# A change to a kernel

A Trainium2 kernel in raw Bass for eight cores. Each change is traced through the code before it is run; then its result is given, and at the end why.

## The inputs

From the reference program:

~~~python
D_MODEL = 1024
BATCH = 8
SEQ = 2048
DEPTH = 2
CHUNK = 64
PLE_DIM = 256
EPS = 1e-6
HG_HEADS = 4
HG_DK = 128
HG_DV = 128
HG_WIDTH = HG_HEADS * HG_DK
CONV_WIDTH = 512
CONV_K = 31
D_FF = 2816
FFN_CONV_K = 3
COL_Q = HG_WIDTH
COL_F = HG_WIDTH
COL_I = HG_HEADS * HG_DV
COL_OG = HG_HEADS * HG_DV
COL_GLU = 2 * CONV_WIDTH
COL_GATE = 2 * D_MODEL
SPLITS = tuple(int(v) for v in np.cumsum([COL_Q, COL_F, COL_I, COL_OG, COL_GLU, D_MODEL]))
IN_COLS = COL_Q + COL_F + COL_I + COL_OG + COL_GLU + COL_GATE
kernel_name = "hybrid_hgrn2_conformer_convffn_ple"
def setup_inputs(seed: int = 0) -> dict:
    key = jax.random.key(seed)
    ks = iter(jax.random.split(key, 32))
    nrm = lambda shape, scale: jax.random.normal(next(ks), shape, jnp.float32) * scale
    gain = lambda shape: 1.0 + nrm(shape, 0.01)
    return {
        "x": nrm((BATCH, SEQ, D_MODEL), 1.0),
        "p": nrm((DEPTH, BATCH, SEQ, PLE_DIM), 1.0),
        "g_mix": gain((DEPTH, D_MODEL)),
        "w_in": nrm((DEPTH, D_MODEL, IN_COLS), D_MODEL ** -0.5),
        "hg_lb_logits": nrm((DEPTH, HG_WIDTH), 0.5),
        "hg_norm_g": gain((DEPTH, HG_DV)),
        "w_br_a": nrm((DEPTH, HG_HEADS * HG_DV, D_MODEL), (HG_HEADS * HG_DV) ** -0.5),
        "b_glu": nrm((DEPTH, COL_GLU), 0.01),
        "conv_w": nrm((DEPTH, CONV_K, CONV_WIDTH), CONV_K ** -0.5),
        "conv_b": nrm((DEPTH, CONV_WIDTH), 0.01),
        "ln_g": gain((DEPTH, CONV_WIDTH)),
        "ln_b": nrm((DEPTH, CONV_WIDTH), 0.01),
        "w_br_b": nrm((DEPTH, CONV_WIDTH, D_MODEL), CONV_WIDTH ** -0.5),
        "w_out": nrm((DEPTH, D_MODEL, D_MODEL), D_MODEL ** -0.5),
        "g_ffn": gain((DEPTH, D_MODEL)),
        "w_up": nrm((DEPTH, D_MODEL, 2 * D_FF), D_MODEL ** -0.5),
        "ffn_conv_w": nrm((DEPTH, FFN_CONV_K, 2 * D_FF), FFN_CONV_K ** -0.5),
        "ffn_conv_b": nrm((DEPTH, 2 * D_FF), 0.01),
        "w_down": nrm((DEPTH, D_FF, D_MODEL), D_FF ** -0.5),
        "g_ple": gain((DEPTH, D_MODEL)),
        "w_ple_gate": nrm((DEPTH, D_MODEL, D_MODEL), D_MODEL ** -0.5),
        "w_ple_proj": nrm((DEPTH, PLE_DIM, D_MODEL), PLE_DIM ** -0.5),
        "g_final": gain((D_MODEL,)),
    }
~~~

## The kernel

This version passes the check below. Parts that the changes do not touch are left out, as marked.

~~~python
from contextlib import ExitStack
import numpy as np
import concourse.bass as bass
import concourse.mybir as mybir
from concourse.bass_utils import run_bass_kernel_spmd
F32 = mybir.dt.float32
BF16 = mybir.dt.bfloat16
AF = mybir.ActivationFunctionType
ALU = mybir.AluOpType
D = 1024
SEQ = 2048
T = 1024
NHALF = 2
DEPTH = 2
EPS = 1e-6
DFF = 2816
NCOL = 273
C_GMIX, C_GFFN, C_GPLE, C_GFIN, C_HGN, C_BGLU, C_FW, C_FB, C_LG0, C_LG1, C_CB, C_LNG, C_LNB = (
    0, 8, 16, 24, 32, 33, 41, 173, 217, 221, 225, 241, 257)
# ... lines 20 to 23 left out
NSLOT = 5
# ... lines 25 to 28 left out
    def tick(self, key, by=1):
        self.n += by
        assert not Sem.fixed or self.pos[key] == self.n, key
        self.pos[key] = self.n
        return by
    def at(self, key):
        return self.pos[key] if Sem.fixed else self.pos.get(key, 1)
class Counting:
    def matmul(self, *a, **k):
        return self
    transpose = activation = tensor_tensor = scalar_tensor_tensor = tensor_scalar = matmul
    tensor_copy = memset = reciprocal = tensor_tensor_scan = dma_start = wait_ge = then_inc = matmul
# ... lines 41 to 51 stand in the diff
        for nm in ["f", "q", "og"] + VCHUNK[i]:
# ... lines 53 to 75 stand in the diff
    (("wo", 0), 4096), (("wo", 1), 4096))]
LAYER += [("ffn", ("up", gv, g), 4096 if g < 5 else 2048) for g in range(6) for gv in range(2)]
# ... lines 78 to 84 stand in the diff
BPAIR = {k: (i + 1) % 3 for i, k in enumerate(BRANCH)}
BPAIR["ga", 0], BPAIR["ga", 1] = 3, 0
WPAIR = [(len(BRANCH) + 1 + oc) % 3 for oc in range(8)]
def build_nc():
    nc = bass.Bass("TRN2", target_bir_lowering=False)
    def din(name, shape):
        return nc.dram_tensor(name, list(shape), F32, kind="ExternalInput").ap()
# ... lines 92 to 100 left out
    with ExitStack() as es:
        def sb(name, shape, dt):
            return es.enter_context(nc.sbuf_tensor(name, shape, dt))
        sems = []
        def sem(name):
            sems.append(Sem(es.enter_context(nc.semaphore(name))))
# ... lines 107 to 110 left out
        ar = sb("arena", [128, ARENA // 2], BF16)
        cv_sb = sb("cv_sb", [128, DEPTH, NCOL], F32)
        cb_sb = sb("cb", [128, NCB], BF16)
        ones_sb = sb("ones", [128, 128], BF16)
        mask_sb = sb("mask", [128, 128], F32)
        smask_sb = sb("smask", [128, 512], F32)
        S32_sb = sb("S32", [128, 512], F32)
# ... lines 118 to 124 left out
        ident, bd, i4 = cb_sb[:, 0:128], cb_sb[:, 128:256], cb_sb[:, 256:288]
        ones, mask, smask, S32 = ones_sb[:], mask_sb[:], smask_sb[:], S32_sb[:]
# ... lines 127 to 130 left out
        def bank(b):
            return pss[b // 2][:, (b % 2) * 512:(b % 2 + 1) * 512]
        def pair(k):
            return pss[k][:, :]
        def A(off, n, dt=BF16):
            size = n * (4 if dt == F32 else 2)
            assert off % 4 == 0 and off + size <= ARENA, (off, n)
            v = ar[:, off // 2:(off + size) // 2]
            return v.bitcast(F32) if dt == F32 else v
        def cvc(l, c, n=1):
            return cv_sb[:, l, c:c + n]
        def sl(t):
            return slice(t * 512, (t + 1) * 512)
        def hs(hd):
            return slice(hd * 128, (hd + 1) * 128)
        def h3(ap):
            return ap.rearrange("p (h v) -> p h v", h=4)
# ... lines 148 to 155 left out
        sog = [A(c * 1024, 512) for c in range(8)]
        sogv = ar[:, 0:4096].rearrange("p (c h t) -> p c h t", c=8, h=4)
        CB = 24576
        QT = [A(CB + c * 3072, 512) for c in range(8)]
        KT = [A(CB + c * 3072 + 1024, 512) for c in range(8)]
        Vt = [A(CB + c * 3072 + 2048, 512) for c in range(8)]
        qkv = ar[:, CB // 2:CB // 2 + 12288].rearrange("p (c x h t) -> p c x h t", c=8, x=3, h=4)
        Kt = [A(16384 + i * 1024, 512) for i in range(2)]
        Sb = [A(18432 + i * 1024, 512) for i in range(2)]
        smT = [A(20480 + i * 1024, 512) for i in range(2)]
        Sp = [S32, A(22528, 512, F32)]
        osq = [A(49152 + i * 1024, 512) for i in range(2)]
        osd = [A(51200, 512, F32), A(77824, 512, F32)]
        ot = [A(53248 + i * 2048, 512, F32) for i in range(2)]
# ... lines 170 to 176 stand in the diff
        z32 = [A(8192 + g * 1024, 256, F32) for g in range(16)]
        z4 = [A(8192 + i * 4096, T, F32).rearrange("p (g f) -> p g f", g=4) for i in range(4)]
        zb = [A(61440 + g * 512, 256) for g in range(16)]
        zb4 = [A(61440 + i * 1024, 512).rearrange("p (g f) -> p g f", g=2) for i in range(8)]
        zsq = [uf[:, g, 8:264] for g in range(16)]
        mt, vt = A(78080, 256, F32), A(73728, 256, F32)
        ucf = ar[:, 65536 // 2:65536 // 2 + 4096].rearrange("p (g f) -> p g f", g=16)
        ucs4 = ar[:, 8192 // 2:8192 // 2 + 4096].rearrange("p (c f) -> p c f", c=4)
        ucs = ar[:, 8192 // 2:8192 // 2 + 4096].rearrange("p (c q f) -> p c q f", c=4, q=4)
        t2 = [A(o, T, F32) for o in (65536, 69632, 73728, 57344, 61440, 24576, 28672, 32768)]
# ... lines 187 to 195 left out
        hh = [[h_sb[:, kc, sl(t)] for t in range(2)] for kc in range(8)]
# ... lines 197 to 200 left out
        W = {}
# ... lines 202 to 209 left out
        w_used = {}
        def wview(key, k, n, off=0):
            return ws_sb[:, W[key] % NSLOT, off:off + k * n].rearrange("p (k n) -> p k n", k=k)
        def w_in(key):
            s_ = s_slot[W[key] % NSLOT]
            return s_.h, s_.at(key)
        s_cv, s_mask, s_ident = sem("cv"), sem("mask"), sem("ident")
# ... lines 217 to 222 left out
        s_gate, s_tanh, s_siluq, s_siluo, s_vt, s_kg = (
            sem("gate"), sem("tanh"), sem("siluq"), sem("siluo"), sem("vt"), sem("kg"))
        s_ln, s_scan, s_mid, s_emc, s_sub, s_expb, s_expa, s_elc, s_qt, s_kt = (
            sem("ln"), sem("scan"), sem("mid"), sem("emc"), sem("sub"), sem("expb"), sem("expa"), sem("elc"), sem("qt"), sem("kt"))
        s_smz, s_s0, s_tr, s_ktok, s_sc, s_smt, s_kv, s_kva, s_st, s_sb = (
            sem("smz"), sem("s0"), sem("tr"), sem("ktok"), sem("sc"), sem("smt"), sem("kv"), sem("kva"), sem("st"), sem("sb"))
        s_o, s_osq, s_ot, s_ss, s_osl, s_osd, s_sog = (
            sem("o"), sem("osq"), sem("ot"), sem("ss"), sem("osl"), sem("osd"), sem("sog"))
        s_kvm, s_wtap = sem("kvm"), sem("wtap")
        s_glub, s_glua, s_sg, s_uh, s_u, s_halo, s_tap, s_conv, s_z32 = (
            sem("glub"), sem("glua"), sem("sg"), sem("uh"), sem("u"), sem("halo"), sem("tap"), sem("conv"), sem("z32"))
        s_uout, s_fold, s_vout, s_unf = ([sem("%s%d" % (n, i)) for i in range(2)] for n in ("uout", "fold", "vout", "unf"))
        s_zb, s_zsq, s_lnm, s_lnq, s_mt, s_mt2, s_var, s_vln, s_vt2, s_cen, s_nrm, s_ucf = (
            sem("zb"), sem("zsq"), sem("lnm"), sem("lnq"), sem("mt"), sem("mt2"), sem("var"), sem("vln"), sem("vinv"), sem("cen"), sem("nrm"), sem("ucf"))
        s_ga, s_bra, s_gb, s_brb, s_sa, s_sbg, s_t1, s_t2, s_y = (
            sem("ga"), sem("bra"), sem("gb"), sem("brb"), sem("sa"), sem("sbg"), sem("t1"), sem("t2"), sem("y"))
# ... lines 239 to 243 left out
        emptied = {}
        def last(b):
            s, key = emptied.get(b, (s_const, "ones"))
            return s.h, s.at(key)
# ... lines 248 to 274 left out
        def group(e, out, pairs):
            for i, (w_, r_) in enumerate(pairs):
                ins = e.matmul(out, w_, r_, start=i == 0, stop=i == len(pairs) - 1)
            return ins
# ... lines 279 to 305 left out
        def pe_gate(e, st, n):
# ... lines 307 to 319 left out
            for c in VCHUNK[n]:
                b = GBANK[n, c]
                if c == 0:
                    e.wait_ge(*w_in(key))
                e.wait_ge(*last(b))
                group(e, bank(b), [(hh[kc][c // 4][:, hs(c % 4)], wview(key, 8, 512)[:, kc, :]) for kc in range(8)]).then_inc(
# ... lines 326 to 384 stand in the diff
            if cc % 2 == 0:
                e.wait_ge(*w_in(key))
            for i, (s_, free) in enumerate(((s_glub, s_sg), (s_glua, s_u))):
                wv = wview(key, 8, 128, (cc % 2) * 2048 + i * 1024)
                for t in range(2):
                    b = (cc * 4 + i * 2 + t) % 6
                    e.wait_ge(*last(b))
                    for kc in range(8):
                        if cc == 0 and i == 0:
                            e.wait_ge(s_h.h, s_h.at((st, t, kc)))
                        ins = e.matmul(bank(b), wv[:, kc, :], hh[kc][t], start=kc == 0, stop=kc == 7)
# ... lines 396 to 410 left out
        def pe_stat(e, st):
            e.wait_ge(*last(7))
            for i in range(8):
                e.wait_ge(s_zb.h, s_zb.at((st, i)))
                for g in (2 * i, 2 * i + 1):
                    ins = e.matmul(bank(7)[:, 0:256], bd, zb[g], start=g == 0, stop=g == 15)
            ins.then_inc(s_lnm.h, s_lnm.tick(st))
            e.wait_ge(*last(6))
# ... lines 419 to 456 stand in the diff
            e.wait_ge(*last(2 * k))
            e.wait_ge(*last(2 * k + 1))
            if what == "ga":
                key = (l, hf, what, oc // 4)
                if oc % 4 == 0:
                    e.wait_ge(*w_in(key))
                wv = wview(key, 8, 512)
                for t in range(2):
                    ins = group(e, bank(2 * k + t), [(wv[:, kc, hs(oc % 4)], hh[kc][t]) for kc in range(8)])
                s_, free = s_ga, s_sa
# ... lines 467 to 478 left out
        def pe_mixer(e, st):
            l, kind, hf = st
# ... lines 481 to 487 left out
                    pe_conv(e, st, g)
                pe_gate(e, st, i)
# ... lines 490 to 500 stand in the diff
                    for kc in range(oc % 4 * 2, oc % 4 * 2 + 2):
                        pe_norm_part(e, (0, "mix", 1), oc // 4, kc)
            def wo(oc, ks):
                p = WPAIR[oc]
                key = (l, hf, "wo", oc // 4)
                wv = wview(key, 8, 512)
# ... lines 507 to 646 left out
        def act_gate1(e, st, n):
            hd, t = n // 2, n % 2
            Aa, Fq, B, C = tmp[n % 2]
            cs = slice(t * 4, (t + 1) * 4)
            e.wait_ge(s_gate.h, s_gate.at((st, n, "f")))
            if n >= 2:
                e.wait_ge(s_kt.h, s_kt.at((st, n - 2)))
            e.activation(out=Aa, in_=bank(GBANK[n, "f"]), func=AF.Tanh, scale=0.5).then_inc(s_tanh.h, s_tanh.tick((st, n)))
            e.wait_ge(s_gate.h, s_gate.at((st, n, "q")))
# ... lines 656 to 699 stand in the diff
                if cc:
                    e.wait_ge(s_u.h, s_u.at((st, cc - 1, t)))
                e.activation(out=sgt[t], in_=bank((cc * 4 + t) % 6), func=AF.Sigmoid, bias=cvc(st[0], C_BGLU + 4 + cc)).then_inc(
                    s_sg.h, s_sg.tick((st, cc, t)))
        def act_conv(e, st, i):
            l = st[0]
            e.wait_ge(s_conv.h, s_conv.at((st, 2 * i + 1)))
            for g in (2 * i, 2 * i + 1):
                src = bank(5 + i % 3)[:, g % 2 * 256:g % 2 * 256 + 256]
                e.activation(out=z32[g], in_=src, func=AF.Identity, bias=cvc(l, C_CB + g)).then_inc(s_z32.h, s_z32.tick((st, g)))
                if g % 4 == 0 and st[2] == 0:
                    e.wait_ge(s_halo.h, s_halo.at((st, "out", g // 4)))
                e.activation(out=zsq[g], in_=src, func=AF.Square, bias=cvc(l, C_CB + g)).then_inc(s_zsq.h, s_zsq.tick((st, g)))
        def act_lnorm(e, st, i):
            l = st[0]
            e.wait_ge(s_nrm.h, s_nrm.at((st, i)))
# ... lines 716 to 733 stand in the diff
                e.wait_ge(s_y.h, s_y.at((st, oc - 2)))
            else:
                e.wait_ge(s_o.h, s_o.at((st, 7)))
            e.activation(out=sga[oc % 2], in_=pair(BPAIR["ga", oc]), func=AF.Tanh, scale=0.5).then_inc(s_sa.h, s_sa.tick((st, oc)))
        def act_mixer(e, st):
            l, kind, hf = st
            for cc in range(4):
# ... lines 741 to 770 stand in the diff
                if first:
                    for kc in range(oc % 4 * 2, oc % 4 * 2 + 2):
                        act_norm_square(e, (0, "mix", 1), oc // 4, kc)
            if first:
# ... lines 775 to 778 left out
        def act_ffn(e, st):
            l, kind, hf = st
# ... lines 781 to 870 left out
        def dve_gate1(e, st, n):
            l = st[0]
            hd = n // 2
            Aa, Fq, B, C = tmp[n % 2]
            e.wait_ge(s_tanh.h, s_tanh.at((st, n)))
            e.tensor_scalar(out=Aa, in0=Aa, scalar1=lbs_sb[:, l, 0, hd:hd + 1], scalar2=lbs_sb[:, l, 1, hd:hd + 1],
                            op0=ALU.mult, op1=ALU.add).then_inc(s_kg.h, s_kg.tick((st, n)))
# ... lines 878 to 884 stand in the diff
            e.wait_ge(s_ln.h, s_ln.at((st, n)))
            e.tensor_tensor_scan(out=C, data0=smask, data1=B, initial=0.0, op0=ALU.mult, op1=ALU.add).then_inc(s_scan.h, s_scan.tick((st, n)))
            e.wait_ge(s_scan.h, s_scan.at((st, n)))
            e.tensor_copy(out=m3[:, hd, cs], in_=C[:, 63::128]).then_inc(s_mid.h, s_mid.tick((st, n)))
# ... lines 889 to 940 stand in the diff
                e.wait_ge(s_ident.h, s_ident.at(0))
            e.tensor_tensor(out=tap[g].rearrange("p (k c) -> p k c", c=32), in0=i4.unsqueeze(1).to_broadcast([128, 36, 32]),
                            in1=wtap_sb[:, g * 36:g * 36 + 36].unsqueeze(2).to_broadcast([128, 36, 32]),
                            op=ALU.mult).then_inc(s_tap.h, s_tap.tick((st, g)))
        def dve_glu(e, st, cc):
            l, kind, hf = st
# ... lines 947 to 965 left out
        def dve_conv(e, st, i):
            if st[2] == 0 and i % 2 == 0:
                g = 2 * i
                e.wait_ge(s_fold[g // 8].h, s_fold[g // 8].at((st, 3)))
                e.tensor_copy(out=halo_sb[:, g:g + 4, :], in_=uf[:, g:g + 4, 256:264]).then_inc(s_halo.h, s_halo.tick((st, "out", g // 4)))
            if i % 4 == 0:
                e.wait_ge(s_uout[i // 4].h, s_uout[i // 4].at(st))
            e.wait_ge(s_z32.h, s_z32.at((st, 2 * i + 1)))
            e.tensor_copy(out=zb4[i], in_=z4[i // 2][:, i % 2 * 2:i % 2 * 2 + 2, :]).then_inc(s_zb.h, s_zb.tick((st, i)))
        def dve_lnorm(e, st, i):
            mb, vb = (v.unsqueeze(1).to_broadcast([128, 4, 256]) for v in (mt, vt))
            e.tensor_tensor(out=z4[i], in0=z4[i], in1=mb, op=ALU.subtract).then_inc(s_cen.h, s_cen.tick((st, i)))
            e.wait_ge(s_cen.h, s_cen.at((st, i)))
# ... lines 979 to 1000 stand in the diff
            e.tensor_tensor(out=vt, in0=mt, in1=mt, op=ALU.mult).then_inc(s_mt2.h, s_mt2.tick(st))
# ... lines 1002 to 1024 stand in the diff
                e.scalar_tensor_tensor(out=sga[oc % 2], in0=sga[oc % 2], scalar=1.0, in1=pair(BPAIR["bra", oc]), op0=ALU.add,
                                       op1=ALU.mult).then_inc(s_t1.h, s_t1.tick((st, oc)))
                e.wait_ge(s_t1.h, s_t1.at((st, oc)))
                e.wait_ge(s_t2.h, s_t2.at((st, oc, 1)))
                e.tensor_tensor(out=y[oc], in0=sga[oc % 2], in1=t2[oc], op=ALU.add).then_inc(s_y.h, s_y.tick((st, oc)))
# ... lines 1030 to 1238 left out
        for c0, nm in ((C_CB, "conv_b"), (C_LNG, "ln_g"), (C_LNB, "ln_b")):
# ... lines 1240 to 1263 left out
        for i, (kind, name, n) in enumerate(LAYER):
# ... lines 1265 to 1294 left out
    key = DEPTH
    if key not in _NC_CACHE:
# ... lines 1297 to 1314 left out
~~~

## The check

Each version is built for the chip and then run in the instruction-level simulator with its race detector on. The run must end, and the outputs must be finite and agree with the reference within bounds. A version can fail by a data race, a semaphore race, a deadlock, NaN or inf, wrong values, a read of memory that it has not written, or a refusal by the build. The simulator fills memory that was never written with NaN and refuses most reads of bytes that still belong to an earlier tile. The race detector takes semaphore waits and drains, with what follows from them, as order. Queue order serves between TensorE's matmuls and transposes, except in the row-tile case below; on another engine it does not order a compute instruction's write after an earlier compute instruction's read, whatever the distance. It also counts as data races, when nothing orders them, two engines on one PSUM bank and 32-partition quadrant, reads included; two matmuls from different row tiles of one tiling mode into one bank and quadrant; and two Pool instructions in which different Q7 cores both read or both write the same 16 partitions, the cores being counted from each operand's start partition. A wait on an engine's compute instruction covers its earlier compute instructions. Most reads of SBUF or PSUM bytes last written under another tensor's name are refused, padding included.

## Change 1, to the kernel above

~~~diff
--- before.py
+++ after.py
@@ -41,11 +41,6 @@
 SCALE = {"early": [[], [0, 1, 2], [3, 4, 5], [6, 7], [8, 9], [10, 11], [12, 13], [14, 15]],
          "late": [[], [], [0, 1], [2, 3, 4], [5, 6, 7], [8, 9, 10], [11, 12, 13], [14, 15]]}
 VCHUNK = [[], [], [0], [1], [2], [3], [4, 5], [6, 7]]
-REC = [("keys", 0), ("outer", 0)]
-for _c in range(8):
-    REC += [("keys", _c + 1), ("rows", _c), ("outer", _c + 1)]
-    if _c % 2:
-        REC += [("scale", _c - 1), ("scale", _c)]
 def gate_banks():
     out, n = {}, 0
     for i in range(8):
@@ -53,23 +48,25 @@
             out[i, nm] = n % 6
             n += 1
     return out
-def fill_order():
-    fill, ring, bank = [], 0, {}
-    for oc in range(8):
-        for nm in ("gb", "brb"):
-            for t in range(2):
-                bank[nm, oc, t] = 5 + ring % 3
-                ring += 1
-                fill += [(nm, oc, t, h) for h in range(2 if nm == "gb" else 1)]
-    for oc in range(2):
-        fill += [("ga", oc, t, h) for t in range(2) for h in range(2)]
-    out, done, first = [], 0, 11
-    for i, f in enumerate(fill):
-        out.append(f)
-        while done * (len(fill) - first) < (i + 1 - first) * len(REC):
-            out.append(REC[done])
-            done += 1
-    return out + REC[done:], bank
+def rec_order():
+    out = [("gb", 0, 0), ("gb", 0, 1), ("keys", 0), ("brb", 0, 0), ("outer", 0), ("brb", 0, 1), ("keys", 1),
+           ("t2", 0, 0), ("t2", 0, 1)]
+    for c in range(8):
+        oc = c + 1
+        if c == 7:
+            out += [("ga", 0), ("rows", 7), ("ga", 1), ("sums", 7), ("osq", 7), ("root", 6), ("root", 7),
+                    ("ot", 7), ("sog", 6), ("sog", 7)]
+        elif c % 2 == 0:
+            more = c < 6
+            out += [("rows", c), ("gb", oc, 0), ("outer", c + 1), ("gb", oc, 1)] + [("keys", c + 2)] * more + [("brb", oc, 0), ("brb", oc, 1)]
+            out += [("sums", c), ("osq", c), ("tanh", oc, 0), ("tanh", oc, 1)] + [("ktok", c + 2), ("sb", c + 2)] * more
+            out += [("ot", c), ("state", c + 1)] + [("sog", c - 1)] * (c > 0) + [("smt", c + 2)] * more + [("t2", oc, 0), ("t2", oc, 1)]
+        else:
+            more = c < 6
+            out += [("gb", oc, 0), ("rows", c), ("gb", oc, 1), ("outer", c + 1)] + [("keys", c + 2)] * more + [("brb", oc, 0), ("brb", oc, 1)]
+            out += [("sums", c), ("tanh", oc, 0), ("osq", c), ("tanh", oc, 1), ("root", c - 1)] + [("ktok", c + 2), ("sb", c + 2)] * more
+            out += [("root", c), ("ot", c), ("state", c + 1)] + [("smt", c + 2)] * more + [("t2", oc, 0), ("sog", c - 1), ("t2", oc, 1)]
+    return out
 LAYER = [("mix", k, n) for k, n in (
     (("glu", 0), 4096), (("glu", 1), 4096), (("h", 0), 3072), (("h", 1), 3072), (("v",), 4096), (("h", 2), 3072), (("h", 3), 3072),
     (("gb", 0), 4096), (("brb",), 4096), (("gb", 1), 4096), (("ga", 0), 4096), (("bra",), 4096), (("ga", 1), 4096),
@@ -78,7 +75,8 @@
 LAYER += [("ffn", ("wd", cb, kh), 2816) for cb in range(4) for kh in range(2)]
 LAYER += [("ple", ("pg", 0), 4096), ("ple", ("pp",), 2048), ("ple", ("pg", 1), 4096)]
 GBANK = gate_banks()
-FILL, FBANK = fill_order()
+ORDER = rec_order()
+FBANK = {k: 5 + i % 3 for i, k in enumerate(k for k in ORDER if k[0] in ("gb", "brb"))}
 BRANCH = [("bra", 0), ("bra", 1)]
 for _c in range(2, 8):
     BRANCH += [("ga", _c), ("bra", _c)]
@@ -170,7 +168,7 @@
         tmp = [[A(49152 + (s * 4 + i) * 2048, 512, F32) for i in range(4)] for s in range(2)]
         elc3, emc3, m3 = (h3(hsm_sb[:, i, :]) for i in range(3))
         sgt = [A(i * 2048, 512, F32) for i in range(2)]
-        tap = [A(24576 + g * 2304, 1152) for g in range(16)]
+        tap = [A((43008 if g < 8 else 24576) + g % 8 * 2304, 1152) for g in range(16)]
         u = [A(61440 + cc * 2048, T).rearrange("p (q f) -> p q f", q=4) for cc in range(4)]
         u4 = ar[:, 61440 // 2:61440 // 2 + 4096].rearrange("p (c f) -> p c f", c=4)
         uf = ar[:, 69632 // 2:69632 // 2 + 16 * 264].rearrange("p (g f) -> p g f", g=16)
@@ -326,59 +324,56 @@
                     s_gate.h, s_gate.tick((st, "v", c)))
                 emptied[b] = s_vt, (st, c)
                 w_used[key] = s_gate, (st, "v", c)
-        def pe_rec(e, st, what, c):
-            if c == 8:
-                return
-            if what == "keys":
-                if c == 0:
-                    e.wait_ge(*last(0))
-                    e.wait_ge(s_kt.h, s_kt.at((st, 6)))
-                    e.wait_ge(s_ident.h, s_ident.at(0))
-                elif c == 4:
-                    e.wait_ge(s_kt.h, s_kt.at((st, 7)))
-                if c > 0:
-                    e.wait_ge(s_ktok.h, s_ktok.at((st, c - 1)))
-                p_tr = bank(0).bitcast(BF16)
-                for hd in range(4):
-                    ins = e.transpose(p_tr[:, hs(hd)], KT[c][:, hs(hd)], ident)
-                ins.then_inc(s_tr.h, s_tr.tick((st, c)))
-                if c == 0:
-                    e.wait_ge(*last(1))
-                else:
-                    e.wait_ge(s_smt.h, s_smt.at((st, c - 1)))
-                for hd in range(4):
-                    b0 = hd * 128
-                    e.matmul(bank(1)[:, b0 + 64:b0 + 128], KT[c][:, b0:b0 + 128], QT[c][:, b0 + 64:b0 + 128], start=True, stop=True)
-                    ins = e.matmul(bank(1)[0:64, b0:b0 + 64], KT[c][:, b0:b0 + 64], QT[c][:, b0:b0 + 64], start=True, stop=True)
-                ins.then_inc(s_sc.h, s_sc.tick((st, c)))
-                emptied[0], emptied[1] = (s_ktok, (st, c)), (s_smt, (st, c))
-            elif what == "outer":
-                if c == 0:
-                    e.wait_ge(*last(2))
-                else:
-                    e.wait_ge(s_kva.h, s_kva.at((st, c - 1)))
-                e.wait_ge(s_ktok.h, s_ktok.at((st, c)))
-                for hd in range(4):
-                    ins = e.matmul(bank(2)[:, hs(hd)], Kt[c % 2][:, hs(hd)], Vt[c][:, hs(hd)], start=True, stop=True)
-                ins.then_inc(s_kv.h, s_kv.tick((st, c)))
-                emptied[2] = s_kva, (st, c)
-            elif what == "rows":
-                if c == 0:
-                    e.wait_ge(*last(3))
-                else:
-                    e.wait_ge(s_ot.h, s_ot.at((st, c - 1)))
-                e.wait_ge(s_smt.h, s_smt.at((st, c)))
-                e.wait_ge(s_sb.h, s_sb.at((st, c)))
-                for hd in range(4):
-                    e.matmul(bank(3)[:, hs(hd)], Vt[c][:, hs(hd)], smT[c % 2][:, hs(hd)], start=True, stop=False)
-                    ins = e.matmul(bank(3)[:, hs(hd)], Sb[c % 2][:, hs(hd)], QT[c][:, hs(hd)], start=False, stop=True)
-                ins.then_inc(s_o.h, s_o.tick((st, c)))
-                emptied[3] = s_ot, (st, c)
+        def pe_keys(e, st, c):
+            if c == 0:
+                e.wait_ge(*last(0))
+                e.wait_ge(s_kt.h, s_kt.at((st, 6)))
+                e.wait_ge(s_ident.h, s_ident.at(0))
+            elif c == 4:
+                e.wait_ge(s_kt.h, s_kt.at((st, 7)))
+            if c > 0:
+                e.wait_ge(s_ktok.h, s_ktok.at((st, c - 1)))
+            p_tr = bank(0).bitcast(BF16)
+            for hd in range(4):
+                ins = e.transpose(p_tr[:, hs(hd)], KT[c][:, hs(hd)], ident)
+            ins.then_inc(s_tr.h, s_tr.tick((st, c)))
+            if c == 0:
+                e.wait_ge(*last(1))
             else:
-                e.wait_ge(*last(4))
-                e.wait_ge(s_osq.h, s_osq.at((st, c)))
-                e.matmul(bank(4), ones, osq[c % 2], start=True, stop=True).then_inc(s_ss.h, s_ss.tick((st, c)))
-                emptied[4] = s_osl, (st, c)
+                e.wait_ge(s_smt.h, s_smt.at((st, c - 1)))
+            for hd in range(4):
+                b0 = hd * 128
+                e.matmul(bank(1)[:, b0 + 64:b0 + 128], KT[c][:, b0:b0 + 128], QT[c][:, b0 + 64:b0 + 128], start=True, stop=True)
+                ins = e.matmul(bank(1)[0:64, b0:b0 + 64], KT[c][:, b0:b0 + 64], QT[c][:, b0:b0 + 64], start=True, stop=True)
+            ins.then_inc(s_sc.h, s_sc.tick((st, c)))
+            emptied[0], emptied[1] = (s_ktok, (st, c)), (s_smt, (st, c))
+        def pe_outer(e, st, c):
+            if c == 0:
+                e.wait_ge(*last(2))
+            else:
+                e.wait_ge(s_kva.h, s_kva.at((st, c - 1)))
+            e.wait_ge(s_ktok.h, s_ktok.at((st, c)))
+            for hd in range(4):
+                ins = e.matmul(bank(2)[:, hs(hd)], Kt[c % 2][:, hs(hd)], Vt[c][:, hs(hd)], start=True, stop=True)
+            ins.then_inc(s_kv.h, s_kv.tick((st, c)))
+            emptied[2] = s_kva, (st, c)
+        def pe_rows(e, st, c):
+            if c == 0:
+                e.wait_ge(*last(3))
+            else:
+                e.wait_ge(s_ot.h, s_ot.at((st, c - 1)))
+            e.wait_ge(s_smt.h, s_smt.at((st, c)))
+            e.wait_ge(s_sb.h, s_sb.at((st, c)))
+            for hd in range(4):
+                e.matmul(bank(3)[:, hs(hd)], Vt[c][:, hs(hd)], smT[c % 2][:, hs(hd)], start=True, stop=False)
+                ins = e.matmul(bank(3)[:, hs(hd)], Sb[c % 2][:, hs(hd)], QT[c][:, hs(hd)], start=False, stop=True)
+            ins.then_inc(s_o.h, s_o.tick((st, c)))
+            emptied[3] = s_ot, (st, c)
+        def pe_ss(e, st, c):
+            e.wait_ge(*last(4))
+            e.wait_ge(s_osq.h, s_osq.at((st, c)))
+            e.matmul(bank(4), ones, osq[c % 2], start=True, stop=True).then_inc(s_ss.h, s_ss.tick((st, c)))
+            emptied[4] = s_osl, (st, c)
         def pe_glu(e, st, cc):
             l, kind, hf = st
             key = (l, hf, "glu", cc // 2)
@@ -419,38 +414,29 @@
             e.wait_ge(s_zsq.h, s_zsq.at((st, 15)))
             group(e, bank(6)[:, 0:256], [(bd, zsq[g]) for g in range(16)]).then_inc(s_lnq.h, s_lnq.tick(st))
             emptied[7], emptied[6] = (s_mt, st), (s_var, st)
-        def pe_fill(e, st, what, oc, t, h):
-            l, kind, hf = st
-            if what == "brb":
-                key, b = (l, hf, "brb"), FBANK["brb", oc, t]
-                e.wait_ge(*last(b))
-                if oc == 0 and t == 0:
-                    e.wait_ge(*w_in(key))
-                    for i in range(2):
-                        e.wait_ge(s_unf[i].h, s_unf[i].at(st))
-                wv = wview(key, 4, 1024)
-                group(e, bank(b), [(wv[:, kc, oc * 128:oc * 128 + 128], ucs[:, kc, :, t * 128:t * 128 + 128]) for kc in range(4)]).then_inc(
-                    s_brb.h, s_brb.tick((st, oc, t)))
-                emptied[b] = s_t2, (st, oc, t)
-                w_used[key] = s_brb, (st, oc, t)
-                return
-            key = (l, hf, what, oc // 4)
-            b = FBANK["gb", oc, t] if what == "gb" else 2 * BPAIR["ga", oc] + t
-            if h == 0:
-                if oc % 4 == 0 and t == 0:
-                    e.wait_ge(*w_in(key))
-                e.wait_ge(*last(b))
+        def pe_brb(e, st, oc, t):
+            l, kind, hf = st
+            key, b = (l, hf, "brb"), FBANK["brb", oc, t]
+            e.wait_ge(*last(b))
+            if oc == 0 and t == 0:
+                e.wait_ge(*w_in(key))
+                for i in range(2):
+                    e.wait_ge(s_unf[i].h, s_unf[i].at(st))
+            wv = wview(key, 4, 1024)
+            group(e, bank(b), [(wv[:, kc, oc * 128:oc * 128 + 128], ucs[:, kc, :, t * 128:t * 128 + 128]) for kc in range(4)]).then_inc(
+                s_brb.h, s_brb.tick((st, oc, t)))
+            emptied[b] = s_t2, (st, oc, t)
+            w_used[key] = s_brb, (st, oc, t)
+        def pe_gb(e, st, oc, t):
+            l, kind, hf = st
+            key, b = (l, hf, "gb", oc // 4), FBANK["gb", oc, t]
+            if oc % 4 == 0 and t == 0:
+                e.wait_ge(*w_in(key))
+            e.wait_ge(*last(b))
             wv = wview(key, 8, 512)
-            for kc in range(h * 4, h * 4 + 4):
-                ins = e.matmul(bank(b), wv[:, kc, hs(oc % 4)], hh[kc][t], start=kc == 0, stop=kc == 7)
-            if h and what == "gb":
-                ins.then_inc(s_gb.h, s_gb.tick((st, oc, t)))
-                emptied[b] = s_sbg, (st, oc, t)
-                w_used[key] = s_gb, (st, oc, t)
-            elif h and t:
-                ins.then_inc(s_ga.h, s_ga.tick((st, oc)))
-                emptied[b - 1] = emptied[b] = s_sa, (st, oc)
-                w_used[key] = s_ga, (st, oc)
+            group(e, bank(b), [(wv[:, kc, hs(oc % 4)], hh[kc][t]) for kc in range(8)]).then_inc(s_gb.h, s_gb.tick((st, oc, t)))
+            emptied[b] = s_sbg, (st, oc, t)
+            w_used[key] = s_gb, (st, oc, t)
         def pe_branch(e, st, what, oc):
             l, kind, hf = st
             k = BPAIR[what, oc]
@@ -490,11 +476,21 @@
             pe_stat(e, st)
             for n in range(2, 8):
                 pe_gate(e, st, n)
-            for what, *a in FILL:
-                if what in ("gb", "brb", "ga"):
-                    pe_fill(e, st, what, *a)
-                else:
-                    pe_rec(e, st, what, *a)
+            for what, *a in ORDER:
+                if what == "keys":
+                    pe_keys(e, st, *a)
+                elif what == "outer":
+                    pe_outer(e, st, *a)
+                elif what == "rows":
+                    pe_rows(e, st, *a)
+                elif what == "sums":
+                    pe_ss(e, st, *a)
+                elif what == "gb":
+                    pe_gb(e, st, *a)
+                elif what == "brb":
+                    pe_brb(e, st, *a)
+                elif what == "ga":
+                    pe_branch(e, st, "ga", *a)
             for what, oc in BRANCH:
                 pe_branch(e, st, what, oc)
                 if what == "bra" and st == (0, "mix", 0):
@@ -656,44 +652,45 @@
             e.activation(out=Fq, in_=bank(GBANK[n, "q"]), func=AF.Silu).then_inc(s_siluq.h, s_siluq.tick((st, n)))
             e.wait_ge(s_gate.h, s_gate.at((st, n, "og")))
             e.activation(out=sogv[:, cs, hd, :], in_=four(bank(GBANK[n, "og"])), func=AF.Silu).then_inc(s_siluo.h, s_siluo.tick((st, n)))
-        def act_gate2(e, st, n):
+        def act_log(e, st, n):
+            Aa, Fq, B, C = tmp[n % 2]
+            e.wait_ge(s_kg.h, s_kg.at((st, n)))
+            e.activation(out=B, in_=Aa, func=AF.Ln, scale=-1.0, bias=1.0).then_inc(s_ln.h, s_ln.tick((st, n)))
+        def act_decay(e, st, n):
             hd, t = n // 2, n % 2
             Aa, Fq, B, C = tmp[n % 2]
             cs = slice(t * 4, (t + 1) * 4)
-            e.wait_ge(s_kg.h, s_kg.at((st, n)))
-            e.activation(out=B, in_=Aa, func=AF.Ln, scale=-1.0, bias=1.0).then_inc(s_ln.h, s_ln.tick((st, n)))
             e.wait_ge(s_mid.h, s_mid.at((st, n)))
             e.activation(out=emc3[:, hd, cs], in_=m3[:, hd, cs], func=AF.Exp).then_inc(s_emc.h, s_emc.tick((st, n)))
             e.wait_ge(s_sub.h, s_sub.at((st, n)))
             e.activation(out=B, in_=C, func=AF.Exp).then_inc(s_expb.h, s_expb.tick((st, n)))
             e.wait_ge(s_expb.h, s_expb.at((st, n)))
             e.activation(out=C, in_=C, func=AF.Exp, scale=-1.0).then_inc(s_expa.h, s_expa.tick((st, n)))
-        def act_rec(e, st, what, c):
-            if what == "keys" and c < 8:
-                if c == 0:
-                    e.wait_ge(s_s0.h, s_s0.at(st))
-                    e.activation(out=Sb[0], in_=S32, func=AF.Copy).then_inc(s_sb.h, s_sb.tick((st, 0)))
-                e.wait_ge(s_tr.h, s_tr.at((st, c)))
-                if c >= 2:
-                    e.wait_ge(s_kv.h, s_kv.at((st, c - 2)))
-                e.activation(out=Kt[c % 2], in_=bank(0).bitcast(BF16)[:, 0:512], func=AF.Copy).then_inc(s_ktok.h, s_ktok.tick((st, c)))
-            elif what == "outer" and c < 7:
-                e.wait_ge(s_st.h, s_st.at((st, c)))
-                if c >= 1:
-                    e.wait_ge(s_o.h, s_o.at((st, c - 1)))
-                e.activation(out=Sb[(c + 1) % 2], in_=Sp[(c + 1) % 2], func=AF.Copy).then_inc(s_sb.h, s_sb.tick((st, c + 1)))
-            elif what == "rows":
-                e.wait_ge(s_o.h, s_o.at((st, c)))
-                if c >= 2:
-                    e.wait_ge(s_ss.h, s_ss.at((st, c - 2)))
-                e.activation(out=osq[c % 2], in_=bank(3), func=AF.Square).then_inc(s_osq.h, s_osq.tick((st, c)))
-            elif what == "scale":
-                e.wait_ge(s_ss.h, s_ss.at((st, c)))
-                if c >= 2:
-                    e.wait_ge(s_sog.h, s_sog.at((st, c - 2)))
-                e.activation(out=osd[c % 2], in_=bank(4), func=AF.Ln, bias=EPS, scale=1.0 / 128).then_inc(s_osl.h, s_osl.tick((st, c)))
-                e.wait_ge(s_osl.h, s_osl.at((st, c)))
-                e.activation(out=osd[c % 2], in_=osd[c % 2], func=AF.Exp, scale=-0.5).then_inc(s_osd.h, s_osd.tick((st, c)))
+        def act_ktok(e, st, c):
+            e.wait_ge(s_tr.h, s_tr.at((st, c)))
+            if c >= 2:
+                e.wait_ge(s_kv.h, s_kv.at((st, c - 2)))
+            e.activation(out=Kt[c % 2], in_=bank(0).bitcast(BF16)[:, 0:512], func=AF.Copy).then_inc(s_ktok.h, s_ktok.tick((st, c)))
+        def act_sb(e, st, c):
+            if c == 0:
+                e.wait_ge(s_s0.h, s_s0.at(st))
+            else:
+                e.wait_ge(s_st.h, s_st.at((st, c - 1)))
+            if c >= 2:
+                e.wait_ge(s_o.h, s_o.at((st, c - 2)))
+            e.activation(out=Sb[c % 2], in_=Sp[c % 2], func=AF.Copy).then_inc(s_sb.h, s_sb.tick((st, c)))
+        def act_osq(e, st, c):
+            e.wait_ge(s_o.h, s_o.at((st, c)))
+            if c >= 2:
+                e.wait_ge(s_ss.h, s_ss.at((st, c - 2)))
+            e.activation(out=osq[c % 2], in_=bank(3), func=AF.Square).then_inc(s_osq.h, s_osq.tick((st, c)))
+        def act_osd(e, st, c):
+            e.wait_ge(s_ss.h, s_ss.at((st, c)))
+            if c >= 2:
+                e.wait_ge(s_sog.h, s_sog.at((st, c - 2)))
+            e.activation(out=osd[c % 2], in_=bank(4), func=AF.Ln, bias=EPS, scale=1.0 / 128).then_inc(s_osl.h, s_osl.tick((st, c)))
+            e.wait_ge(s_osl.h, s_osl.at((st, c)))
+            e.activation(out=osd[c % 2], in_=osd[c % 2], func=AF.Exp, scale=-0.5).then_inc(s_osd.h, s_osd.tick((st, c)))
         def act_glu(e, st, cc):
             for t in range(2):
                 e.wait_ge(s_glub.h, s_glub.at((st, cc, t)))
@@ -716,18 +713,17 @@
             for g in range(4 * i, 4 * i + 4):
                 e.activation(out=ucf[:, g, :], in_=z32[g], func=AF.Silu, bias=cvc(l, C_LNB + g), scale=cvc(l, C_LNG + g)).then_inc(
                     s_ucf.h, s_ucf.tick((st, g)))
-        def act_fill(e, st, what, oc, t, h):
-            if what == "gb" and h:
-                e.wait_ge(s_gb.h, s_gb.at((st, oc, t)))
-                if oc == 0 and t == 0:
-                    for i in range(2):
-                        e.wait_ge(s_vout[i].h, s_vout[i].at((st, 3)))
-                elif oc == 3:
-                    e.wait_ge(s_kt.h, s_kt.at((st, 7)))
-                elif oc >= 5:
-                    e.wait_ge(s_o.h, s_o.at((st, oc - 4)))
-                e.activation(out=t2[oc][:, sl(t)], in_=bank(FBANK["gb", oc, t]), func=AF.Tanh, scale=0.5).then_inc(
-                    s_sbg.h, s_sbg.tick((st, oc, t)))
+        def act_sgb(e, st, oc, t):
+            e.wait_ge(s_gb.h, s_gb.at((st, oc, t)))
+            if oc == 0 and t == 0:
+                for i in range(2):
+                    e.wait_ge(s_vout[i].h, s_vout[i].at((st, 3)))
+            elif oc == 3:
+                e.wait_ge(s_kt.h, s_kt.at((st, 7)))
+            elif oc >= 5:
+                e.wait_ge(s_o.h, s_o.at((st, oc - 4)))
+            e.activation(out=t2[oc][:, sl(t)], in_=bank(FBANK["gb", oc, t]), func=AF.Tanh, scale=0.5).then_inc(
+                s_sbg.h, s_sbg.tick((st, oc, t)))
         def act_sga(e, st, oc):
             e.wait_ge(s_ga.h, s_ga.at((st, oc)))
             if oc >= 2:
@@ -741,30 +737,56 @@
                 act_glu(e, st, cc)
                 if cc == 0 and before(st):
                     act_root(e, before(st))
-            for i in range(8):
+            for i in range(4):
                 act_conv(e, st, i)
             act_gate1(e, st, 0)
+            act_conv(e, st, 4)
+            act_log(e, st, 0)
+            act_conv(e, st, 5)
+            act_decay(e, st, 0)
+            act_conv(e, st, 6)
+            act_conv(e, st, 7)
             act_gate1(e, st, 1)
             e.wait_ge(s_lnm.h, s_lnm.at(st))
             e.activation(out=mt, in_=bank(7)[:, 0:256], func=AF.Identity, scale=1.0 / 512).then_inc(s_mt.h, s_mt.tick(st))
-            act_gate2(e, st, 0)
+            act_gate1(e, st, 2)
+            act_log(e, st, 1)
+            act_log(e, st, 2)
             e.wait_ge(s_var.h, s_var.at(st))
             e.activation(out=vt, in_=vt, func=AF.Ln, bias=EPS).then_inc(s_vln.h, s_vln.tick(st))
             e.wait_ge(s_vln.h, s_vln.at(st))
             e.activation(out=vt, in_=vt, func=AF.Exp, scale=-0.5).then_inc(s_vt2.h, s_vt2.tick(st))
-            act_gate2(e, st, 1)
-            for n in (2, 4, 6):
-                for m in (n, n + 1):
-                    act_gate1(e, st, m)
-                    if m < 6:
-                        act_lnorm(e, st, m - 2)
-                act_gate2(e, st, n)
-                act_gate2(e, st, n + 1)
-            for what, *a in FILL:
-                if what in ("gb", "brb", "ga"):
-                    act_fill(e, st, what, *a)
-                else:
-                    act_rec(e, st, what, *a)
+            act_decay(e, st, 1)
+            act_decay(e, st, 2)
+            for n in (3, 5):
+                act_gate1(e, st, n)
+                act_lnorm(e, st, n - 3)
+                act_gate1(e, st, n + 1)
+                act_lnorm(e, st, n - 2)
+                act_log(e, st, n)
+                act_log(e, st, n + 1)
+                act_decay(e, st, n)
+                act_decay(e, st, n + 1)
+            act_gate1(e, st, 7)
+            act_sgb(e, st, 0, 0)
+            act_sgb(e, st, 0, 1)
+            act_log(e, st, 7)
+            act_sb(e, st, 0)
+            act_ktok(e, st, 0)
+            act_decay(e, st, 7)
+            act_ktok(e, st, 1)
+            act_sb(e, st, 1)
+            for what, *a in ORDER:
+                if what == "ktok":
+                    act_ktok(e, st, *a)
+                elif what == "sb":
+                    act_sb(e, st, *a)
+                elif what == "osq":
+                    act_osq(e, st, *a)
+                elif what == "root":
+                    act_osd(e, st, *a)
+                elif what == "tanh":
+                    act_sgb(e, st, *a)
             first = st == (0, "mix", 0)
             for oc in range(8):
                 act_sga(e, st, oc)
@@ -878,7 +900,7 @@
             for c in VCHUNK[n]:
                 e.wait_ge(s_gate.h, s_gate.at((st, "v", c)))
                 e.tensor_copy(out=Vt[c], in_=bank(GBANK[n, c])).then_inc(s_vt.h, s_vt.tick((st, c)))
-        def dve_gate2(e, st, n):
+        def dve_log(e, st, n):
             hd, t = n // 2, n % 2
             Aa, Fq, B, C = tmp[n % 2]
             cs = slice(t * 4, (t + 1) * 4)
@@ -889,52 +911,55 @@
             e.wait_ge(s_mid.h, s_mid.at((st, n)))
             e.tensor_tensor(out=four(C), in0=four(C), in1=m3[:, hd, cs].unsqueeze(2).to_broadcast([128, 4, 128]),
                             op=ALU.subtract).then_inc(s_sub.h, s_sub.tick((st, n)))
+        def dve_decay(e, st, n):
+            hd, t = n // 2, n % 2
+            Aa, Fq, B, C = tmp[n % 2]
+            cs = slice(t * 4, (t + 1) * 4)
             e.wait_ge(s_expb.h, s_expb.at((st, n)))
             e.tensor_copy(out=elc3[:, hd, cs], in_=B[:, 127::128]).then_inc(s_elc.h, s_elc.tick((st, n)))
             e.tensor_tensor(out=qkv[:, cs, 0, hd, :], in0=four(Fq), in1=four(B), op=ALU.mult).then_inc(s_qt.h, s_qt.tick((st, n)))
             e.wait_ge(s_expa.h, s_expa.at((st, n)))
             e.tensor_tensor(out=qkv[:, cs, 1, hd, :], in0=four(Aa), in1=four(C), op=ALU.mult).then_inc(s_kt.h, s_kt.tick((st, n)))
-        def dve_rec(e, st, what, c):
-            l = st[0]
-            if what == "keys" and c < 8:
-                if c == 0:
-                    e.wait_ge(s_emc.h, s_emc.at((st, 7)))
-                    e.tensor_tensor(out=h3(S32), in0=h3(S32), in1=emc3[:, :, 0:1].to_broadcast([128, 4, 128]),
-                                    op=ALU.mult).then_inc(s_s0.h, s_s0.tick(st))
-                e.wait_ge(s_sc.h, s_sc.at((st, c)))
-                if c >= 2:
-                    e.wait_ge(s_o.h, s_o.at((st, c - 2)))
-                sm3, sc3 = h3(smT[c % 2]), h3(bank(1))
-                e.tensor_tensor(out=sm3[:, :, 64:128], in0=sc3[:, :, 64:128], in1=mask[:, 64:128].unsqueeze(1).to_broadcast([128, 4, 64]), op=ALU.mult)
-                e.tensor_tensor(out=sm3[0:64, :, 0:64], in0=sc3[0:64, :, 0:64], in1=mask[0:64, 0:64].unsqueeze(1).to_broadcast([64, 4, 64]),
-                                op=ALU.mult).then_inc(s_smt.h, s_smt.tick((st, c)))
-            elif what == "outer" and c < 8:
-                a_, b_ = Sp[c % 2], Sp[(c + 1) % 2]
-                e.wait_ge(s_kv.h, s_kv.at((st, c)))
-                e.wait_ge(s_sb.h, s_sb.at((st, max(c - 1, 0))))
-                if c == 0:
-                    e.wait_ge(s_s0.h, s_s0.at(st))
-                    e.wait_ge(s_elc.h, s_elc.at((st, 7)))
-                else:
-                    e.wait_ge(s_st.h, s_st.at((st, c - 1)))
-                e.tensor_tensor(out=b_, in0=bank(2), in1=a_, op=ALU.add).then_inc(s_kva.h, s_kva.tick((st, c)))
-                e.wait_ge(s_kva.h, s_kva.at((st, c)))
-                s_ = s_kvm if c < 7 else s_st
-                e.tensor_tensor(out=h3(b_), in0=h3(b_), in1=elc3[:, :, c:c + 1].to_broadcast([128, 4, 128]), op=ALU.mult).then_inc(s_.h, s_.tick((st, c)))
-                if c < 7:
-                    e.wait_ge(s_kvm.h, s_kvm.at((st, c)))
-                    e.tensor_tensor(out=h3(b_), in0=h3(b_), in1=emc3[:, :, c + 1:c + 2].to_broadcast([128, 4, 128]),
-                                    op=ALU.mult).then_inc(s_st.h, s_st.tick((st, c)))
-            elif what == "rows":
-                e.wait_ge(s_osq.h, s_osq.at((st, c)))
-                if c >= 2:
-                    e.wait_ge(s_sog.h, s_sog.at((st, c - 2)))
-                e.scalar_tensor_tensor(out=ot[c % 2], in0=bank(3), scalar=cvc(l, C_HGN), in1=sog[c], op0=ALU.mult,
-                                       op1=ALU.mult).then_inc(s_ot.h, s_ot.tick((st, c)))
-            elif what == "scale":
-                e.wait_ge(s_osd.h, s_osd.at((st, c)))
-                e.wait_ge(s_ot.h, s_ot.at((st, c)))
-                e.tensor_tensor(out=sog[c], in0=ot[c % 2], in1=osd[c % 2], op=ALU.mult).then_inc(s_sog.h, s_sog.tick((st, c)))
+        def dve_s0(e, st):
+            e.wait_ge(s_emc.h, s_emc.at((st, 6)))
+            e.tensor_tensor(out=h3(S32), in0=h3(S32), in1=emc3[:, :, 0:1].to_broadcast([128, 4, 128]),
+                            op=ALU.mult).then_inc(s_s0.h, s_s0.tick(st))
+        def dve_smt(e, st, c):
+            e.wait_ge(s_sc.h, s_sc.at((st, c)))
+            if c >= 2:
+                e.wait_ge(s_o.h, s_o.at((st, c - 2)))
+            sm3, sc3 = h3(smT[c % 2]), h3(bank(1))
+            e.tensor_tensor(out=sm3[:, :, 64:128], in0=sc3[:, :, 64:128], in1=mask[:, 64:128].unsqueeze(1).to_broadcast([128, 4, 64]), op=ALU.mult)
+            e.tensor_tensor(out=sm3[0:64, :, 0:64], in0=sc3[0:64, :, 0:64], in1=mask[0:64, 0:64].unsqueeze(1).to_broadcast([64, 4, 64]),
+                            op=ALU.mult).then_inc(s_smt.h, s_smt.tick((st, c)))
+        def dve_state(e, st, c):
+            a_, b_ = Sp[c % 2], Sp[(c + 1) % 2]
+            e.wait_ge(s_kv.h, s_kv.at((st, c)))
+            e.wait_ge(s_sb.h, s_sb.at((st, max(c - 1, 0))))
+            if c == 0:
+                e.wait_ge(s_s0.h, s_s0.at(st))
+            else:
+                e.wait_ge(s_st.h, s_st.at((st, c - 1)))
+            if c in (0, 3):
+                e.wait_ge(s_emc.h, s_emc.at((st, 7 if c else 6)))
+            e.tensor_tensor(out=b_, in0=bank(2), in1=a_, op=ALU.add).then_inc(s_kva.h, s_kva.tick((st, c)))
+            e.wait_ge(s_kva.h, s_kva.at((st, c)))
+            s_ = s_kvm if c < 7 else s_st
+            e.tensor_tensor(out=h3(b_), in0=h3(b_), in1=elc3[:, :, c:c + 1].to_broadcast([128, 4, 128]), op=ALU.mult).then_inc(s_.h, s_.tick((st, c)))
+            if c < 7:
+                e.wait_ge(s_kvm.h, s_kvm.at((st, c)))
+                e.tensor_tensor(out=h3(b_), in0=h3(b_), in1=emc3[:, :, c + 1:c + 2].to_broadcast([128, 4, 128]),
+                                op=ALU.mult).then_inc(s_st.h, s_st.tick((st, c)))
+        def dve_ot(e, st, c):
+            e.wait_ge(s_osq.h, s_osq.at((st, c)))
+            if c >= 2:
+                e.wait_ge(s_sog.h, s_sog.at((st, c - 2)))
+            e.scalar_tensor_tensor(out=ot[c % 2], in0=bank(3), scalar=cvc(st[0], C_HGN), in1=sog[c], op0=ALU.mult,
+                                   op1=ALU.mult).then_inc(s_ot.h, s_ot.tick((st, c)))
+        def dve_sog(e, st, c):
+            e.wait_ge(s_osd.h, s_osd.at((st, c)))
+            e.wait_ge(s_ot.h, s_ot.at((st, c)))
+            e.tensor_tensor(out=sog[c], in0=ot[c % 2], in1=osd[c % 2], op=ALU.mult).then_inc(s_sog.h, s_sog.tick((st, c)))
         def dve_tap(e, st, g):
             if g == 0:
                 e.wait_ge(s_wtap.h, s_wtap.at(st[0]))
@@ -979,22 +1004,27 @@
             if i == 0:
                 e.wait_ge(s_vt2.h, s_vt2.at(st))
             e.tensor_tensor(out=z4[i], in0=z4[i], in1=vb, op=ALU.mult).then_inc(s_nrm.h, s_nrm.tick((st, i)))
-        def dve_fill(e, st, what, oc, t, h):
-            if what == "brb":
-                e.wait_ge(s_brb.h, s_brb.at((st, oc, t)))
-                e.wait_ge(s_sbg.h, s_sbg.at((st, oc, t)))
-                v = t2[oc][:, sl(t)].rearrange("p (f q) -> p f q", q=4)
-                e.scalar_tensor_tensor(out=v, in0=v, scalar=1.0, in1=bank(FBANK["brb", oc, t]).rearrange("p (q f) -> p f q", q=4),
-                                       op0=ALU.add, op1=ALU.mult).then_inc(s_t2.h, s_t2.tick((st, oc, t)))
+        def dve_t2(e, st, oc, t):
+            e.wait_ge(s_brb.h, s_brb.at((st, oc, t)))
+            e.wait_ge(s_sbg.h, s_sbg.at((st, oc, t)))
+            v = t2[oc][:, sl(t)].rearrange("p (f q) -> p f q", q=4)
+            e.scalar_tensor_tensor(out=v, in0=v, scalar=1.0, in1=bank(FBANK["brb", oc, t]).rearrange("p (q f) -> p f q", q=4),
+                                   op0=ALU.add, op1=ALU.mult).then_inc(s_t2.h, s_t2.tick((st, oc, t)))
         def dve_mixer(e, st):
             l, kind, hf = st
             if hf == 0:
                 e.memset(S32, 0.0).then_inc(s_s0.h, s_s0.tick((st, "zero")))
             for cc in range(4):
                 dve_glu(e, st, cc)
-            for i in range(8):
+            for i in range(4):
                 dve_conv(e, st, i)
             dve_gate1(e, st, 0)
+            dve_conv(e, st, 4)
+            dve_log(e, st, 0)
+            for i in range(5, 8):
+                dve_conv(e, st, i)
+            e.wait_ge(s_conv.h, s_conv.at((st, 15)))
+            dve_decay(e, st, 0)
             dve_gate1(e, st, 1)
             e.wait_ge(s_mt.h, s_mt.at(st))
             e.wait_ge(s_lnq.h, s_lnq.at(st))
@@ -1002,23 +1032,41 @@
             e.wait_ge(s_mt2.h, s_mt2.at(st))
             e.scalar_tensor_tensor(out=vt, in0=bank(6)[:, 0:256], scalar=1.0 / 512, in1=vt, op0=ALU.mult, op1=ALU.subtract).then_inc(
                 s_var.h, s_var.tick(st))
-            dve_gate2(e, st, 0)
-            dve_gate2(e, st, 1)
-            for n in (2, 4, 6):
-                for m in (n, n + 1):
-                    if m < 6:
-                        dve_lnorm(e, st, m - 2)
-                    dve_gate1(e, st, m)
-                dve_gate2(e, st, n)
-                dve_gate2(e, st, n + 1)
+            dve_gate1(e, st, 2)
+            dve_log(e, st, 1)
+            dve_log(e, st, 2)
+            dve_decay(e, st, 1)
+            dve_decay(e, st, 2)
+            for n in (3, 5):
+                dve_lnorm(e, st, n - 3)
+                dve_gate1(e, st, n)
+                dve_lnorm(e, st, n - 2)
+                dve_gate1(e, st, n + 1)
+                dve_log(e, st, n)
+                dve_log(e, st, n + 1)
+                dve_decay(e, st, n)
+                dve_decay(e, st, n + 1)
+            dve_gate1(e, st, 7)
             e.wait_ge(s_ucf.h, s_ucf.at((st, 15)))
             for i in range(2):
                 e.memset(h3(smT[i])[64:128, :, 0:64], 0.0).then_inc(s_smz.h, s_smz.tick((st, i)))
-            for what, *a in FILL:
-                if what in ("gb", "brb", "ga"):
-                    dve_fill(e, st, what, *a)
-                else:
-                    dve_rec(e, st, what, *a)
+            dve_s0(e, st)
+            dve_smt(e, st, 0)
+            dve_log(e, st, 7)
+            dve_state(e, st, 0)
+            dve_decay(e, st, 7)
+            dve_smt(e, st, 1)
+            for what, *a in ORDER:
+                if what == "smt":
+                    dve_smt(e, st, *a)
+                elif what == "state":
+                    dve_state(e, st, *a)
+                elif what == "ot":
+                    dve_ot(e, st, *a)
+                elif what == "sog":
+                    dve_sog(e, st, *a)
+                elif what == "t2":
+                    dve_t2(e, st, *a)
             for oc in range(8):
                 e.wait_ge(s_bra.h, s_bra.at((st, oc)))
                 e.wait_ge(s_sa.h, s_sa.at((st, oc)))
~~~

### Trace

1. Hunks in order.
- `REC` goes. `fill_order` becomes `rec_order`, and `FBANK` is taken from `ORDER` (banks 5 to 7).
- `tap[g]`: g<8 now at 43008+2304g, g>=8 at 24576+2304(g-8).
- PE: `pe_rec` and `pe_fill` are split; `ga` 0 and 1 go through `pe_branch`.
- ACT: `act_gate2` is split into `act_log` and `act_decay`; `act_rec` is split; the mixer order changes, with `act_gate1(0)` after `act_conv(3)`.
- DVE: the same splits, a new wait on `s_conv` 15, and `s_emc`/`s_elc` waits changed in `dve_s0` and `dve_state`.

2. Banks of `FBANK`. The order gb00, gb01, brb00, brb01, gb10, gb11, brb10, brb11, gb20 gives 5, 6, 7, 5, 6, 7, 5, 6, 7. gb00 waits `last(5)`: `gate_banks` numbers 32 groups, so (7,"og") is 29, bank 5, emptied by ACT in `act_gate1(7)` ahead of `act_sgb(0,0)`. gb11 waits for t2(0,0), which comes earlier in `ORDER`. brb11 (bank 6) waits for tanh(1,0), whose input gb10 is earlier on PE. No circle here.

3. Prelude. PE: gb00, gb01, keys0, brb00, outer0, brb01, keys1. ACT: log7, sb0, ktok0, decay7, ktok1, sb1. DVE: s0, smt0, log7, state0, decay7, smt1. keys0 needs kt(6), issued before. ktok0 needs tr(0). outer0 needs ktok0. state0 needs kv(0). decay7 on ACT needs `s_sub` from log7, which stands ahead of state0. keys1 needs ktok0 and smt0. Every wait points backwards.

4. Middle trip, c=3. PE `sums` 3 waits osl(2), made by `root` 2; ACT reaches that after tanh(4,0), osq 3 and tanh(4,1), none of which needs sums 3. DVE `ot` 3 needs sog(1), issued in trip 2. Last trip: sums 7 waits root 6, which needs ss(6) and sog(4); sog 4 is in trip 5. keys, ktok, sb and smt end at 7 in trip 5, and state 7 is in trip 6. No deadlock is visible.

5. Does `dve_state` lose order on `elc3` now that the `s_elc` wait is gone? state(0) waits `s_kv` 0; PE outer0 follows keys0, which waited `s_kt` 6, and that DVE instruction follows the elc copy of n=6. For chunks 4 to 7, keys4 waits kt(7) ahead of outer4. `emc3` column 4 is first read in state(3), and `if c in (0, 3)` supplies `s_emc` 7. Ordered.

6. Does the moved `tap` meet `tmp` or `QT`? Taps 0 to 7 span 43008..61440, and tmp[0] is 49152..57344. ACT writes tmp[0] after `act_conv(3)`, which waits `s_conv` at 7, so those taps have been read. tmp[1] Aa and Fq (57344..61440) come after conv 7. QT and KT, from 24576, are first written in `dve_decay(0)`, directly after `e.wait_ge(s_conv.h, s_conv.at((st, 15)))`. B of tmp[1] (61440) covers `zb`; `act_log(1)` comes after ACT waited `s_lnm`. These close.

7. Later overlays. t2[3] (57344) waits kt(7). t2[5..7] (24576..36864) wait o(1), o(2), o(3), covering chunks 0 to 3. Sb[0], Kt and smT lie over z32; `act_sb(0)` waits `s_s0`, which DVE issues after `s_ucf` 15, and `act_ktok(0)` now follows `act_sb(0)`. Closed.

8. What else does `act_gate1(0)` write? `out=sogv[:, cs, hd, :]` with n=0: cs 0..3, hd 0, so 256 bytes at 0, 1024, 2048 and 3072. `sgt = [A(i * 2048, 512, F32) ...]` holds 0..4096, so sog[2] and sog[3] lie on sgt[1]. The consumer of sgt[1] at cc=3, t=1 is the DVE GLU behind `s_u` (3,1): `act_glu` itself waits `s_u` of (cc-1, t) before reusing `sgt[t]`. Is that read finished before the early write?

9. Order before the change: the write followed `act_conv(7)`, hence conv 15, which reads folded groups of cc=3, so u(3,1) was complete. Now only conv 7 stands ahead. Groups 0 to 7 belong to cc 0 and 1, with `s_fold[g // 8]` index 0. That chain reaches u(1,1), not u(3,1).

10. The gate's own banks. `pe_glu` at cc=3 uses (12..15)%6: glub in 0 and 1, freed by `s_sg`; glua in 2 and 3, freed by `s_u` (3,0) and (3,1). Gate n=0 has f in 0, q in 1, og in 2. The og matmul therefore waits u(3,0) only; bank 3, which carries u(3,1), is first asked for by gate n=1. A wait on t=0 does not cover the later t=1 instruction on DVE.

11. Conv banks: i=0 takes 5, emptied by u(2,1); 6 and 7 are not GLU banks; i=3 takes 5 again, freed on ACT. None gives u(3,1).

12. Half 0: `if g % 4 == 0 and st[2] == 0` waits `s_halo` (st,"out",0), issued by `dve_conv(0)` after all `dve_glu`, so it covers the read. Half 1 skips that wait. In half 1 nothing printed orders ACT's Silu into bytes 2048..4096 after DVE's read of sgt[1]. The body of `dve_glu` and the head of `pe_conv` are left out; a tap or halo copy placed after glu(3,1) and awaited by conv 0 to 7 would close the gap, but no printed line shows one.

13. Correction to step 12's weight: the convs and gate 0's f and q matmuls normally run well after u(3,1), so values would likely be right. The race detector counts waits, not time.

14. Remaining places. `act_gate1(2)` waits kt(0), and DVE's `dve_decay(0)` stands before `dve_gate1(2)`. `dve_lnorm` indices 0,1 then 2,3 match ACT. `ga` 0 uses banks 6 and 7, freed by t2(7,1) and sbg(7,1); `ga` 1 uses 0 and 1, freed by ktok(7) and smt(7). The operands keep their engines and memories.

15. Weighing: deadlock, bank order and the tap overlay close. The one open access is the `sogv` write over `sgt[1]` in half 1, whose former cover through conv 15 has been removed. A data race is forecast, with doubt because of the left-out GLU lines.

Verdict before the run: it fails with a data race (chance of passing: 44 in 100).

### Result

The version failed with a data race.

~~~text
RaceCondition: Single-core race (core 0)
WRITE(arena) without proper synchronization with prior op READ(arena) which is DVE instruction #286, but this WRITE is only synchronized with DVE instructions through #283.
Prior Instruction I-16247 : DVE TensorScalarPtr out=[dt.bfloat16@arena_set+33920:[[39936, 128], [256, 4], [1, 128]]] in=[dt.float32@ps1_set+512:[[1024, 128], [1, 4], [4, 128]], dt.float32@cv_sb_set+36:[[546, 128], [1, 1]], dt.float32@arena_set+512:[[19968, 128], [1, 4], [4, 128]]] op0=AluOpType.add reverse0=False op1=AluOpType.mult reverse1=False apply_transpose=False is_tensor_scalar_addr=False is_scalar_tensor_tensor=True is_tensor_tensor_scan=False negate_second_output=False  update:S[u]++1
Current Instruction I-13101 : ACT Activation out=[dt.bfloat16@arena_set:[[39936, 128], [512, 4], [1, 128]]] in=[dt.float32@ps1_set:[[1024, 128], [1, 512]], 0, 1, 0] func=ActivationFunctionType.Silu  update:S[siluo]++1
~~~

## Trying a fix

Steps 8 to 12 found this. READ #286 is the GLU of cc=3, t=1: float32 offset 512 is `sgt[1]`, `ps1_set+512` bank 3. The WRITE is gate 0's `sogv` Silu from bank 2, covered only through #283. The repair waits for `s_u` (st, 3, 1) directly before that Silu.

~~~diff
--- before.py
+++ after.py
@@ -652,4 +652,6 @@
             e.activation(out=Fq, in_=bank(GBANK[n, "q"]), func=AF.Silu).then_inc(s_siluq.h, s_siluq.tick((st, n)))
             e.wait_ge(s_gate.h, s_gate.at((st, n, "og")))
+            if n == 0:
+                e.wait_ge(s_u.h, s_u.at((st, 3, 1)))
             e.activation(out=sogv[:, cs, hd, :], in_=four(bank(GBANK[n, "og"])), func=AF.Silu).then_inc(s_siluo.h, s_siluo.tick((st, n)))
         def act_log(e, st, n):
~~~

The awaited count comes from the reader itself, and DVE issues every `dve_glu` before `dve_conv(0)` and `dve_gate1(0)`, so the wait can form no circle. No count or byte changes. Gate 1 writes from 4096 on, clear of `sgt`. The remaining risk is a second race hidden by this one, chiefly where the moved taps are rebuilt in left-out lines; the printed overlays otherwise close. Chance of passing: 70 in 100.

The patched version passed the check.

The run confirms the cause and the single hunk, and no second race appeared in the moved taps, whose rebuild sits in left-out lines; the patched version was not run on a chip. The patch cures the fault and keeps the whole new order. The wait holds gate 0's `sogv` Silu, and what ACT issues after it, until the last GLU read of `sgt[1]` is done. In half 0 the `s_halo` wait already gave that order. The printed lines show no other place to mend.

## Why change 1 failed

The deciding rule comes from the message and the stated check: a write must come after an earlier read of its bytes by another engine through semaphore waits or drains, or what follows from them. Before the change, gate 0 followed `act_conv(e, st, 7)`, whose wait for conv 15 likely carried u(3,1) through the fold; `pe_conv` is left out. The Trainium skill's architecture overview calls unsynced access to one memory a real hazard, so a chip could spoil the GLU gate; this was not run on a chip.

The trace in hindsight. The forecast was right. Steps 8, 10 and 12 decided it and hold. Steps 9 and 12 rested on left-out lines: the fold waits in `pe_conv` and the body of `dve_glu`. The result settles that doubt, since nothing there ordered the pair. Step 13, on likely values, is a guess and was not run. The deadlock, tap and bank findings of steps 2 to 7 agree with the patched version passing.

To carry over. When a block that writes an overlaid buffer is moved ahead of other work on its engine, list the readers and writers of the old contents by byte range and check that the remaining order reaches the last of them on each engine, for each half separately. The wait for a reused PSUM bank covers only the reader that freed that bank, the compute instructions that reader's engine issued before it, and what those instructions had themselves waited for.
